# A change to a kernel

A Trainium2 kernel in raw Bass. Each change is traced through the code before it is run; then its result is given, and at the end why.

## The inputs

From the reference program:

~~~python
D_MODEL = 1024
BATCH = 1
SEQ = 512
DEPTH = 1
DEC_BATCH = 8
DEC_SEQ = 4
PAST_LEN = 256
PAGE_SIZE = 128
HEAD_DIM = 64
H_A = 4
DSA_PAIRS = ((128, 1), (512, 4), (2048, 16))
H_B_GROUP = 2
H_B = H_B_GROUP * len(DSA_PAIRS)
H_C = 6
W_A = H_A * HEAD_DIM
W_B = H_B * HEAD_DIM
W_C = H_C * HEAD_DIM
N_BRANCH = 3
MLSTM_CHUNK = 64
FORGET_BIAS = 3.0
MOBA_BLOCK = 256
MOBA_TOPK = 3
MOBA_QCHUNK = 64
REL_BUCKETS = 32
REL_MAX_DIST = 2048
D_FF = ((8 * D_MODEL + 3 * 256 - 1) // (3 * 256)) * 256
SPLIT_SIZES = (W_A, W_A, W_A, W_A, H_A, H_A, W_B, W_B, W_B, W_C, W_C, W_C, N_BRANCH * D_MODEL)
N_IN = sum(SPLIT_SIZES)
SPLIT_IDX = [int(i) for i in np.cumsum(SPLIT_SIZES)[:-1]]
EPS = 1e-6
kernel_name = 'hybrid_mlstm_dilated_moba_decoder_step'
~~~

The reference program's inputs, by name, type and shape:

~~~text
x_prompt: float32 [1, 512, 1024]
x_sample: float32 [8, 4, 1024]
state_mlstm_C: float32 [1, 8, 4, 64, 64]
state_mlstm_n: float32 [1, 8, 4, 64]
state_mlstm_m: float32 [1, 8, 4]
cache_dsa_kv1: float32 [1, 8, 128, 2, 2, 64]
cache_dsa_kv2: float32 [1, 8, 256, 2, 2, 64]
cache_dsa_kv3: float32 [1, 8, 256, 2, 2, 64]
cache_moba_k: float32 [1, 20, 128, 6, 64]
cache_moba_v: float32 [1, 20, 128, 6, 64]
page_table: int32 [8, 2]
norm_mix: float32 [1, 1024]
w_in: float32 [1, 1024, 6408]
b_if: float32 [1, 8]
mlstm_gain: float32 [1, 256]
rel_bias: float32 [32, 12]
w_br_a: float32 [1, 256, 1024]
w_br_b: float32 [1, 384, 1024]
w_br_c: float32 [1, 384, 1024]
w_out: float32 [1, 1024, 1024]
norm_ffn: float32 [1, 1024]
w_gate_up: float32 [1, 1024, 5632]
w_down: float32 [1, 2816, 1024]
norm_final: float32 [1024]
~~~

## The kernel

This version passes the check below. Parts that the changes do not touch are left out, as marked.

~~~python
from contextlib import ExitStack
import numpy as np
import concourse.bass as bass
from concourse import mybir
ALU = mybir.AluOpType
ACT = mybir.ActivationFunctionType
AXX = mybir.AxisListType.X
F32 = mybir.dt.float32
F32R = mybir.dt.float32r
P = 128
D = 1024
KD = D // P
TP, NB, TB = 512, 8, 4
TS = NB * TB
T = TP + TS
HALF = (256, T - 256)
NT = TP // P
HD = 64
# ... lines 19 to 23 left out
REV = 640
NEG = -1e30
EPS = 1e-6
SCALE = HD ** -0.5
HEADS = 12
# ... lines 29 to 46 left out
C_ID, C_CM, C_SM, C_BM, C_NM = 0, 128, 256, 288, 296
# ... lines 48 to 74 left out
        self.eng, self.sem, self.n = eng, sem, 0
# ... lines 76 to 81 left out
    def then(self, ins):
        self.do(ins)
        self.sync()
class Side:
    END = 1e9
    def __init__(self, *programs):
        self.programs = [[next(p, self.END), p] for p in programs]
    def until(self, time):
        while True:
            first = min(self.programs, key=lambda p: p[0])
            if first[0] > time:
                return
            first[0] = next(first[1], self.END)
def build(nc, I, O, X):
    with ExitStack() as ctx:
# ... lines 97 to 101 left out
        def sem(name):
            if name not in sems:
                sems[name] = ctx.enter_context(nc.semaphore(name))
            return sems[name]
        class Map:
            def __init__(self, at, size=None):
                self.at = at
                self.end = top - 64 if size is None else at + size
            def __call__(self, name, shape, dt=F32):
                n = 4 * int(np.prod(shape[1:]))
                assert self.at + n <= self.end, (name, self.at, n, self.end)
                t = nc.alloc_sbuf_tensor_at(name, shape, dt, offset=self.at)
                self.at += n + (-n % 64)
                return t
        keep = Map(low)
        con = keep("con", [P, C_W])
        ident = con[:, C_ID:C_ID + P]
        rowc = keep("rowc", [HA, R_W])
        vecs = keep("vecs", [P, 26])
        ones = keep("ones", [P, P])
        eps = keep("eps", [P, 1])
        one = keep("one", [P, 1])
# ... lines 124 to 141 left out
        a_b = a_a + 14720
        a_s = a_b + 12288
        qT = Map(a_q)("qT", [P, 8, T])
# ... lines 145 to 153 left out
        va_tok = m("va_tok", [P, NT + 1, HA, HD + 1])
# ... lines 155 to 168 left out
        ssx = m("ssx", [P, NT + 1])
# ... lines 170 to 172 left out
        rb = m("rb", [33, HEADS])
# ... lines 174 to 185 left out
        hA = m("hA", [P, NT + 1, HA, HD])
        C0n = m("C0n", [P, NB, 2, HD + 1])
        QpA = m("QpA", [P, 2, NB, TS])
# ... lines 189 to 201 left out
        m = Map(a_k + 5 * TB4, 3 * TB4)
        kws = m("kws", [TS, HA * HD])
        hsq = m("hsq", [P, (NT + 1) * HA, HD])
        zp = Map(sq_at)("zp", [P, 2, TP])
        m = Map(a_b, 12288)
# ... lines 207 to 221 stand in the diff
        m = Map(a_v)
        y_hi, y_lo = (m(n, [P, 8, T], F32R) for n in ("y_hi", "y_lo"))
        mg_hi = m("mg_hi", [P, KD, T], F32R)
        mt = m("mt", [P, 2, T])
        mg_lo = Map(a_q)("mg_lo", [P, KD, T], F32R)
        m = Map(region)
# ... lines 228 to 232 left out
        acc = ctx.enter_context(nc.psum_tensor("acc", [P, 8, 512], F32))
# ... lines 234 to 247 left out
        n_proj = len(blocks)
# ... lines 249 to 282 left out
        holder, before = {}, {}
# ... lines 284 to 336 left out
        def products(pe, side, w, x_hi, x_lo, kx=0, part=None, late=False):
# ... lines 338 to 387 left out
        def store_tok(pool, t):
            pool.wait_ge(sem("tok_done"), 2 * t + 2)
            prompt, sample = token_place(t)
# ... lines 391 to 393 left out
            if name[1] == "b":
# ... lines 395 to 399 left out
                pool.dma_start(dst, sample).then_inc(done, 16)
            else:
# ... lines 402 to 405 left out
                pool.dma_start(dst, sample).then_inc(done, 16)
# ... lines 407 to 418 left out
            widths.append(off)
# ... lines 420 to 427 stand in the diff
            return Sb[:, u % 2, 0:widths[u]] if u < ND else Sc[:, (u - ND) % 5, 0:widths[u]]
# ... lines 429 to 436 stand in the diff
            ring_count.append((ring_count[n - 4] if n >= 4 else 0) + (16 if q < 3 else 256))
        def ring_tiles(what, q):
            n = ring_order.index((what, q))
# ... lines 440 to 445 stand in the diff
        def x_pair(b):
# ... lines 447 to 452 stand in the diff
                def beside():
                    yield 2.6
                    sp.wait_ge(sem("rstd_done"), 2)
                    for h in range(HA):
                        p = par(h)
                        sp.dma_start(C0n[p:p + HD, :, h // 2, 0:HD], I["state_mlstm_C"][0, :, h].rearrange("b k v -> k b v")).then_inc(sem("st_in"), 16)
                        sp.dma_start(C0n[p:p + HD, :, h // 2, HD], I["state_mlstm_n"][0, :, h].rearrange("b k -> k b"),
                                     allow_slow_non_contiguous=True).then_inc(sem("st_in"), 16)
                    for g in range(3):
                        yield 4 + g
                        n = LW[g]
                        sp.dma_start(o_skv[g][0, :, 0:n - TB].rearrange("b w s h d -> b (w s h d)"),
                                     caches[g][0, :, TB:n].rearrange("b w s h d -> b (w s h d)")).then_inc(sem("moved_up"), 16)
# ... lines 466 to 472 stand in the diff
                        if n < 4:
                            sp.wait_ge(sem("o_mm"), len(segs))
                            sp.wait_ge(sem("new4"), 2)
                            sp.wait_ge(sem("v_stored"), 32 * 6)
                        else:
                            was, qq = ring_order[n - 4]
# ... lines 479 to 485 stand in the diff
                            src = caches[q].rearrange("o b (c p) s h d -> p (o b c) s (h d)", p=P)
                            sp.dma_start(ring[n % 4][:, 0:c, :], src[:, :, s, :]).then_inc(ring_in[n % 4], 16)
                        else:
                            cache = I["cache_moba_k"] if what == "k" else I["cache_moba_v"]
                            for m, page in enumerate(pages):
                                src = cache[0, bass.ds(page, 1)].rearrange("o p h d -> p (o h d)")
                                sp.dma_start(ring[n % 4][:, m, :], src[:, P * (q - 3):P * (q - 2)]).then_inc(ring_in[n % 4], 16)
                        if n == 3:
                            sp.wait_ge(sem("rev_out"), 16)
                            for head in range(HEADS):
# ... lines 496 to 498 left out
                                src = bass.AP(X["rev"].tensor, REV * head + TP - 1 - w,
# ... lines 500 to 502 left out
                side = Side(beside())
                sp.dma_start(con[:, C_ID:C_ID + P], X["con"][:, C_ID:C_ID + P]).then_inc(sem("con_in"), 16)
                for i in (0, 1, NT, 2, 3):
                    if i < NT:
                        sp.dma_start(x_tok[:, i, :], I["x_prompt"][0, P * i:P * (i + 1), :]).then_inc(sem(f"x_in{i}"), 16)
# ... lines 508 to 512 left out
                sp.dma_start(con[:, P:C_W], X["con"][:, P:C_W]).then_inc(sem("masks_in"), 16)
# ... lines 514 to 517 left out
                sp.dma_start(scan[:, :, :], X["scan"]).then_inc(sem("row_in"), 16)
                sp.dma_start(rowc[:, :], X["rowc"]).then_inc(sem("row_in"), 16)
                sp.dma_start(oh[:, :, :], X["oh"]).then_inc(sem("oh_in"), 16)
                sp.dma_start(rb[0:32, :], I["rel_bias"]).then_inc(sem("oh_in"), 16)
# ... lines 522 to 525 left out
                for i in range(NT + 1):
                    sp.wait_ge(sem("y_left"), i + 1)
                    sp.wait_ge(sem("y_right"), i + 1)
                    if i < NT:
                        sp.dma_start(o_yp[0, P * i:P * (i + 1), :], o_st[:, i, :]).then_inc(sem("y_stored"), 16)
                    else:
                        sp.dma_start(o_ys.rearrange("b t d -> (b t) d"), o_st[0:TS, i, :]).then_inc(sem("y_stored"), 16)
                sp.wait_ge(sem("moved_up"), 48)
                sp.wait_ge(sem("y_stored"), 16 * (NT + 1))
# ... lines 535 to 551 stand in the diff
                                        ALU.mult).then_inc(sem("xg_made"), 1)
# ... lines 553 to 563 stand in the diff
                    pool.dma_start(tab_d[2 * g:2 * g + 2, :], tab[0:2, g, :]).then_inc(sem("tab_out"), 16)
# ... lines 565 to 569 left out
                pool.dma_start(o_sm.rearrange("o b h -> (o h) b"), m_row[:, TP + TB - 1:T:TB],
# ... lines 571 to 598 left out
                bias_tiles(TTc[:, :, :], 6, sem("ttc_in"))
# ... lines 600 to 614 stand in the diff
                        st.then(nc.gpsimd.tensor_tensor(mt[:, 0, :], mt[:, 0, :], gated_part(k, c), ALU.add))
                    nc.gpsimd.nop().then_inc(sem("mg_done"), 1)
# ... lines 617 to 622 left out
            @blk.tensor
# ... lines 624 to 630 stand in the diff
                        n = P if i < NT else TS
                        pe.wait_ge(sem("diag_done"), i + 1)
                        out = acc[:, 6, P * i:P * i + n] if i < NT else acc[:, 7, 64:64 + TS]
                        nc.tensor.matmul(out, ones[0:n, :], diag[0:n, i, 0:n], start=True, stop=True).then_inc(sem("rstd_mm"), 1)
# ... lines 635 to 641 stand in the diff
                        if n >= 2:
                            pe.wait_ge(sem("tab_ev"), 2 * (n - 1))
                        heads = rb[:, 2 * (kind - 1):2 * kind] if kind else rb[:, 6:HEADS]
# ... lines 645 to 648 left out
                def turn():
                    for t, w in enumerate(turns):
# ... lines 651 to 654 left out
                        src = turned_from(t)
# ... lines 656 to 660 left out
                        nc.tensor.transpose(acc[0:TS, 2, 0:P], src[:, TP:T], ident).then_inc(sem("tok_tr"), 1)
                def mlstm():
# ... lines 663 to 770 left out
                def turn_p(n):
# ... lines 772 to 775 left out
                    src = scores_in(u)
# ... lines 777 to 789 left out
                def attention():
                    for u in range(ND + 1):
                        for c in range(3):
                            if u < ND:
                                yield unit_time(u, (1 + c) / 16)
                                scores(unit_segs[u][c])
                        for c in range(3):
                            if u >= 1:
                                yield T_DIL + u + (5, 8, 12)[c] / 16
                                turn_p(unit_segs[u - 1][c])
                                yield T_DIL + u + (7, 11, 15)[c] / 16
                                outputs(unit_segs[u - 1][c])
                    for c in range(NU - ND + 3):
                        u = ND + c
                        if u < NU:
                            yield unit_time(u, 0)
                            scores(unit_segs[u][0])
                        if 3 <= c:
                            yield unit_time(u, 0.25)
                            outputs(unit_segs[u - 3][0])
                        if 2 <= c < NU - ND + 2:
                            yield unit_time(u, 0.75)
                            turn_p(unit_segs[u - 2][0])
                def sample():
# ... lines 814 to 820 left out
                    def turn_k(n):
# ... lines 822 to 825 left out
                        tiles, done, count = ring_tiles("k", q)
# ... lines 827 to 834 left out
                    for n in range(6 * NB):
                        m, b = divmod(n, NB)
                        q = Q_ORDER[m]
                        yield T_SA + T_QK + n * D_QK
# ... lines 839 to 841 left out
                        if b == 0:
# ... lines 843 to 849 stand in the diff
                    for half in range(2):
                        ins = nc.tensor.matmul(acc[:, 6 + half, 0:HALF[half]], ones[:, :], two(ssq, half), start=True, stop=True)
                    ins.then_inc(sem("ssq_mm"), 1)
                def sample_outputs():
                    yield T_SA + T_P
                    pe.wait_ge(sem("p4"), 1)
                    for c in range(6):
                        ins = nc.tensor.transpose(acc[:, 3 + c // 4, P * (c % 4):P * (c % 4 + 1)],
                                                  S4[:, c // 2, P * (c % 2):P * (c % 2 + 1)], ident)
# ... lines 859 to 886 stand in the diff
                        ins = nc.tensor.transpose(x_bank(k, i // 2)[:, P * (i % 2):P * (i % 2 + 1)],
                                                  x_tok[:, i, P * k:P * (k + 1)], ident)
# ... lines 889 to 892 left out
                nc.tensor.transpose(acc[:, 7, 0:26], vrow[:, :], ident[0:26, 0:26]).then_inc(sem("v_tr"), 1)
# ... lines 894 to 905 left out
                side = Side(rstd_rows(), bias_rows(), turn(), mlstm(), attention(), sample(), sample_outputs(), second_norm())
# ... lines 907 to 912 left out
                def tile_split(w):
                    if w == 0:
                        return first_tile
# ... lines 916 to 922 stand in the diff
                        return lambda half, k: pe.wait_ge(sem("h2_lo_done"), k + 1)
# ... lines 924 to 957 left out
            def _(act):
                a = Steps(act, sem("act_step"))
                def rstd_rows():
                    yield 0.1
                    act.wait_ge(sem("h_lo_done"), KD + 4)
                    for b in (4, 5):
                        nc.scalar.copy(*x_pair(b)).then_inc(sem("xt_act"), 1)
                    squares(3), squares(NT)
                    nc.scalar.activation(ssx[:, :], ssx[:, :], ACT.Sqrt, bias=eps[:, :], scale=1.0 / D).then_inc(sem("std_done"), 1)
                    yield 1.3
                    act.wait_ge(sem("rstd_mm"), NT + 1)
                    nc.scalar.copy(rstd[:, 0:TP], acc[:, 6, :]).then_inc(sem("rstd_done"), 1)
                    nc.scalar.copy(rstd[:, TP:T], acc[:, 7, 64:64 + TS]).then_inc(sem("rstd_done"), 1)
                def bias_rows():
                    for n, kind in enumerate((1, 2, 3, 0)):
# ... lines 973 to 975 left out
                        nc.scalar.copy(tab[0:m, n, 0:512], acc[0:m, b, 0:512]).then_inc(sem("tab_ev"), 1)
# ... lines 977 to 983 stand in the diff
                        name, i = kinds[w]
                        if t in k_stores and k_stores.index(t) >= 2:
                            n = k_stores.index(t)
# ... lines 987 to 990 left out
                        src, ssrc = acc[:, 2, 0:TP], acc[0:TS, 2, 0:P]
                        if name == "va":
                            src = src.rearrange("p (i h d) -> p i h d", h=2, d=HD)
                            ssrc = ssrc.rearrange("p (h d) -> p h d", d=HD)
                        else:
                            src = src.rearrange("p (i c) -> p i c", c=P)
                        nc.scalar.copy(pr, src).then_inc(sem("tok_done"), 1)
                        yield w + 1 + 13 / 16
                        act.wait_ge(sem("tok_tr"), 2 * t + 2)
                        nc.scalar.copy(sa, ssrc).then_inc(sem("tok_done"), 1)
                def mlstm():
# ... lines 1002 to 1004 left out
                    nc.scalar.activation(rB[:, :], rB[:, :], ACT.Ln, bias=one[0:HA, :]).then_inc(sem("ln_done"), 1)
# ... lines 1006 to 1014 left out
                    for h in range(HA):
                        yield 4.1 + 0.2 * h
                        act.wait_ge(sem("g_mm"), h + 1)
                        nc.scalar.copy(G[:, h, :], acc[:, 4 + h, :]).then_inc(sem("g_ev"), 1)
# ... lines 1019 to 1021 left out
                    for u in range(HA * NT):
                        h, i = divmod(u, NT)
# ... lines 1024 to 1030 stand in the diff
                            nc.scalar.copy(zp[p:p + HD, h % 2, :], kT[p:p + HD, h // 2, 0:TP]).then_inc(sem("zp_in"), 1)
                        yield T_ML + h + (-0.1, 0.12, 0.24, 0.36)[i]
# ... lines 1033 to 1049 left out
                    nc.scalar.activation(rs[:, :], rs[:, :], ACT.Sqrt, bias=eps[:, :], scale=1.0 / HD).then_inc(sem("rs_std"), 1)
# ... lines 1051 to 1079 left out
                def attention():
# ... lines 1081 to 1115 left out
                def sample():
                    for n in range(6 * NB):
                        yield T_SA + T_QK + (n - 0.5) * D_QK
                        act.wait_ge(sem("kt_tr"), n + 1)
                        if n >= 2:
                            act.wait_ge(sem("qk4"), n - 1)
                        w = P * NC4[Q_ORDER[n // NB]]
# ... lines 1123 to 1143 stand in the diff
                            yield w + 1.2
                            act.wait_ge(sem("mg_done"), k + 1)
                            nc.scalar.activation(mg_hi[:, k, :], mt[:, 0, :], ACT.Copy, scale=0.5).then_inc(sem("mg_hi_done"), 1)
                    for k in range(KD):
                        yield n_merge + k + 1.03
                        act.wait_ge(acc_ev, sum_at[n_merge + k] + 2)
                        nc.scalar.activation(h_hi[:, k, :], xT[:, k, :], ACT.Copy, scale=vecs[:, 8 + k:9 + k]).then_inc(sem("h2_hi_done"), 1)
                        if k >= 2:
                            act.wait_ge(sem("ssq2_done"), k - 1)
                        nc.scalar.activation(sq[:, k % 2, :], xT[:, k, :], ACT.Square).then_inc(sem("sq2_done"), 1)
                def feed():
# ... lines 1155 to 1159 left out
                    for w in range(n_wout, n_gu):
# ... lines 1161 to 1167 left out
                        else:
                            k = 2 * j + r - 2
                            act.wait_ge(sem("s_done"), k + 1)
                            nc.scalar.copy(s_hi[:, k, :], gx[:, r - 2, :]).then_inc(sem("s_hi_done"), 1)
# ... lines 1172 to 1188 left out
                                             scale=vecs[:, k:k + 1]).then_inc(sem("h_hi_done"), 1)
                act.dma_start(vrow[0:8, :], I["norm_mix"].rearrange("o (k p) -> (o k) p", p=P)).then_inc(sem("vec_in"), 16)
# ... lines 1191 to 1201 stand in the diff
                act.wait_ge(sem("xs_tr"), 1)
                nc.scalar.copy(xT[:, :, TP:T], acc[:, 7, 0:KD * TS].rearrange("p (k n) -> p k n", n=TS)).then_inc(sem("xs_ev"), 1)
# ... lines 1204 to 1206 left out
                side = Side(rstd_rows(), bias_rows(), turn(), mlstm(), attention(), gates(), sample(), sample_softmax(), merge(), feed())
# ... lines 1208 to 1214 left out
                nc.scalar.activation(rt[:, 0:NT], acc[:, 7, 0:NT], ACT.Sqrt, bias=eps[:, :], scale=1.0 / D).then_inc(sem("rt_std"), 1)
# ... lines 1216 to 1223 left out
            def _(dve):
                v = Steps(dve, sem("dve_step"))
                def evac(w, half):
                    if w < n_proj:
                        name, i = kinds[w]
                        idx, src, ready = summed(w, half)
# ... lines 1230 to 1253 left out
                    elif w < n_merge and info[w][0] == "gate":
                        _, j, r = info[w]
                        idx, src, ready = summed(w, half)
# ... lines 1257 to 1265 left out
                    elif w < n_merge:
                        k = info[w][1]
                        g, n = gs[(k // 2) % 2], k % 2
                        for c in ((0,) if half == 0 else (1, 2)):
# ... lines 1270 to 1274 left out
                            for hf in range(2):
                                idx, src, ready = summed(w, 2 * c + hf)
# ... lines 1277 to 1281 left out
                    elif w < n_wout:
                        k = w - n_merge
                        idx, src, ready = summed(w, half)
# ... lines 1285 to 1291 left out
                    elif w < n_gu:
# ... lines 1293 to 1301 left out
                        idx, src, ready = summed(w, half)
# ... lines 1303 to 1305 left out
                        if half == 1 and r >= 2:
                            dve.wait_ge(acc_ev, idx + 1)
                            v.then(nc.vector.tensor_tensor(gx[:, r - 2, :], gx[:, r - 2, :], sg[:, r - 2, :], ALU.mult))
                            nc.vector.nop().then_inc(sem("s_done"), 1)
                    else:
# ... lines 1311 to 1314 left out
                        idx, src, ready = summed(w, half)
                        dve.wait_ge(mm_done, ready)
                        nc.vector.tensor_tensor(two(xT[:, k, :], half), src, two(xT[:, k, :], half), ALU.add).then_inc(acc_ev, 1)
# ... lines 1318 to 1326 left out
                def feed():
                    for k in range(KF):
                        yield n_wout + 4 * (k // 2) + 3 + k % 2 + 0.26
                        dve.wait_ge(sem("s_hi_done"), k + 1)
# ... lines 1331 to 1340 stand in the diff
                            yield w + 1 + (0.35 if w + 1 < n_merge else 0.1)
                            dve.wait_ge(sem("mg_hi_done"), k + 1)
                            nc.vector.scalar_tensor_tensor(mg_lo[:, k, :], mt[:, 0, :], 0.5, mg_hi[:, k, :].bitcast(F32),
                                                           ALU.mult, ALU.subtract).then_inc(sem("mg_lo_done"), 1)
                def rstd_rows():
                    yield 0.5
                    dve.wait_ge(sem("std_done"), 1)
                    v.then(nc.vector.reciprocal(ssx[:, :], ssx[:, :]))
                    for i in range(NT + 1):
                        nc.vector.tensor_scalar(diag[:, i, :], ident, ssx[:, i:i + 1], None, ALU.mult).then_inc(sem("diag_done"), 1)
                    dve.wait_ge(sem("rstd_done"), 2)
                def mlstm():
# ... lines 1353 to 1358 left out
                    nc.vector.nop().then_inc(sem("f_ready"), 1)
# ... lines 1360 to 1413 left out
                    for h in range(HA):
# ... lines 1415 to 1417 left out
                        for i in range(NT):
# ... lines 1419 to 1430 left out
                            nc.vector.tensor_tensor(PT[:, A_OFF[i]:A_OFF[i] + n], acc[:, 3 + u % 3, 0:n],
# ... lines 1432 to 1438 stand in the diff
                        v.do(nc.vector.tensor_copy(
                            bass.AP(at.tensor, at.offset, [at.ap[0], [TS + TB, NB], [1, TB]]),
                            qT[p:p + HD, h // 2, TP:T].rearrange("p (b t) -> p b t", t=TB)))
                    v.sync()
                    nc.vector.nop().then_inc(sem("qp_done"), 1)
# ... lines 1444 to 1466 left out
                    o = oA[:, :].rearrange("p (h c) -> p h c", c=HD + 1)
# ... lines 1468 to 1474 stand in the diff
                    dve.wait_ge(sem("dc_mm"), 1)
                    v.then(nc.vector.tensor_scalar(dcy[:, :, :], acc[:, 3, 0:2 * NB].rearrange("p (a b) -> p a b", b=NB), -1.0, None, ALU.mult))
                    for h in range(HA):
# ... lines 1478 to 1483 left out
                        nc.vector.nop().then_inc(sem("vb_done"), 1)
# ... lines 1485 to 1493 left out
                        nc.vector.nop().then_inc(sem("cn_done"), 1)
# ... lines 1495 to 1547 left out
                def attention():
# ... lines 1549 to 1574 left out
                def sample():
                    yield T_SA + 0.1
                    dve.wait_ge(sem("tok_done"), 2 * len(turns))
# ... lines 1578 to 1584 stand in the diff
                    v.sync()
                    nc.vector.nop().then_inc(sem("q4"), 1)
                    yield T_SA + 1.6
                    dve.wait_ge(sem("new_mm"), 1)
                    dve.wait_ge(sem("mask_in"), 16 * HEADS)
                    dve.wait_ge(sem("masks_in"), 16)
                    new = S4[:, :, 2 * P:2 * P + TS]
                    v.then(nc.vector.tensor_copy(nb4[:, :, :], S4[:, :, 2 * P:2 * P + TB]))
                    v.then(nc.vector.tensor_tensor(new, acc[:, 2, 0:3 * TS].rearrange("p (g n) -> p g n", n=TS),
                                                   con[:, C_NM:C_NM + TS].unsqueeze(1).broadcast_to([P, 3, TS]), ALU.add))
                    v.then(nc.vector.tensor_tensor(new.rearrange("p g (b t) -> p g b t", t=TB), new.rearrange("p g (b t) -> p g b t", t=TB),
                                                   nb4[:, :, :].unsqueeze(2).broadcast_to([P, 3, NB, TB]), ALU.add))
                def queries():
                    for m, q in enumerate(Q_ORDER):
# ... lines 1599 to 1605 stand in the diff
                            p = HD * h
                            c = HD * half + TS * h
                            at = Qpad[p:p + HD, half, 0, c:c + 1]
                            v.do(nc.vector.tensor_copy(
                                bass.AP(at.tensor, at.offset, [at.ap[0], [P + TB, NB], [1, TB]]),
                                qT[p:p + HD, 2 + q, TP:T].rearrange("p (b t) -> p b t", t=TB)))
# ... lines 1612 to 1627 stand in the diff
                    v.then(nc.vector.reciprocal(dn4[:, 0:3], dn4[:, 0:3]))
# ... lines 1629 to 1644 stand in the diff
                    for k in range(KD):
                        dve.wait_ge(sem("h_hi_done"), KD * half + 2 * (k // 2) + 2)
                        sl = slice(HB * half, HB * (half + 1))
                        nc.vector.scalar_tensor_tensor(h_lo[:, k, sl], x_bank(k, half), vecs[:, k:k + 1],
                                                       h_hi[:, k, sl].bitcast(F32), ALU.mult, ALU.subtract).then_inc(sem("h_lo_done"), 1)
# ... lines 1650 to 1660 left out
                nc.vector.tensor_tensor(h_lo[:, :, TP:T], xg[:, :, :], h_hi[:, :, TP:T].bitcast(F32),
                                        ALU.subtract).then_inc(sem("xs_lo"), 1)
                x_kept(2)
                x_kept(3)
# ... lines 1665 to 1671 stand in the diff
                        split_lo(dve, w + 1)
                    side.until(w + 0.5)
                    evac(w, 0)
                    side.until(w + 1)
# ... lines 1676 to 1693 left out
def kernel(**inputs):
# ... lines 1695 to 1698 left out
    arrays.update(con=wide_constants(), rowc=row_constants(), scan=scan_constants(), oh=bias_selectors())
# ... lines 1700 to 1704 left out
    aps["rev"] = nc.dram_tensor("rev", (P, HEADS * REV), F32, kind="Internal").ap()
# ... lines 1706 to 1708 left out
~~~

## The check

Each version is built for the chip and then run in the instruction-level simulator with its race detector on. The run must end, and the outputs must be finite and agree with the reference within bounds. A version can fail by a data race, a semaphore race, a deadlock, NaN or inf, wrong values, a read of memory that it has not written, or a refusal by the build. The simulator fills memory that was never written with NaN and refuses most reads of bytes that still belong to an earlier tile.

## Change 1, to the kernel above

~~~diff
--- before.py
+++ after.py
@@ -207,15 +207,13 @@
         Qpad = m("Qpad", [P, 2, NB, P])
         vn = m("vn", [TS, HEADS * HD])
         kTn = m("kTn", [P, 6, TS])
-        m = Map(a_b, 8192)
-        PT4 = m("PT4", [P, 3, 2, P])
-        PTn = m("PTn", [TS, 3, P])
         Qs = Map(a_k + 6 * TB4, 2 * TB4)("Qs", [P, 6, 2 * TS])
         ring = [Map(a_v)("ring0", [P, 16, P]), Map(a_v + 8192)("ring1", [P, 16, P]),
                 Map(a_v + 16384)("ring2", [P, 16, P]), Map(a_s)("ring3", [P, 16, P])]
         KTs = Map(a_s + 8192, 2048)("KTs", [P, 2, 256])
         m = Map(a_s + 10240)
         S4 = m("S4", [P, 3, 2 * P + TS])
+        PTn = m("PTn", [TS, 3, P])
         nb4 = m("nb4", [P, 3, TB])
         mx4 = m("mx4", [P, 4])
         dn4 = m("dn4", [P, 4])
@@ -420,8 +418,8 @@
         T_DIL, T_BLK = 18, 27
         T_ML, T_MS = 8, 12
         T_SA = 33
-        T_QK, D_QK = 0.95, 0.055
-        T_P, D_PV = 4.35, 0.17
+        T_QK, D_QK = 1.45, 0.048
+        T_SM, T_P, D_PV = 3.9, 5.05, 0.055
         def unit_time(u, part):
             return T_DIL + u + part if u < ND else T_BLK + (u - ND + part) / 4
         def scores_in(u):
@@ -429,8 +427,10 @@
         def bias_of(h, c0, w):
             return (TTb[:, h] if h < 6 else TTc[:, h - 6])[:, c0:c0 + w]
         NC4 = (1, 2, 2, 2, 2, 2)
-        Q_ORDER = (3, 0, 4, 1, 5, 2)
-        ring_order = [(what, q) for what in "kv" for q in Q_ORDER]
+        Q_ORDER = (1, 3, 0, 4, 2, 5)
+        V_ORDER = (3, 0, 1, 4, 2, 5)
+        ring_order = [("k", q) for q in Q_ORDER] + [("v", q) for q in V_ORDER]
+        pv = [(3, 0), (0, 0), (3, 1), (1, 0), (4, 0), (1, 1), (4, 1), (2, 0), (5, 0), (2, 1), (5, 1)]
         ring_in = [sem(f"ring_in{i}") for i in range(4)]
         ring_count = []
         for n, (_, q) in enumerate(ring_order):
@@ -440,6 +440,12 @@
             return ring[n % 4], ring_in[n % 4], ring_count[n]
         def gated_part(k, c):
             return mt[:, c, :] if c < 2 else sq[:, k % 2, :]
+        Y_LAST = 8
+        Y_PART = (0, 1, 2, 3, Y_LAST, 4, 5, 6, 7)
+        def y_part(t, n):
+            if n == Y_LAST:
+                return t[:, 2:8, TP:T]
+            return t[:, n, 0:T if n < 2 else TP]
         HB = HALF[0]
         def x_bank(k, half):
             return acc[:, 4 * half + k // 2, HB * (k % 2):HB * (k % 2 + 1)]
@@ -447,6 +453,8 @@
             return (xT[:, 2 * (b % 4):2 * (b % 4) + 2, HB * (b // 4):HB * (b // 4 + 1)],
                     acc[:, b, :].rearrange("p (k n) -> p k n", n=HB))
         A_OFF = (0, 512, 896, 1152)
+        SET = {name: n + 1 for n, name in enumerate(("ones", "eps", "one", "zp_even", "zp_odd", "rb", "ssx", "va", "qpa", "ha",
+                                                     "qpad", "qs", "s4"))}
         with nc.Block() as blk:
             @blk.sync
             def _(sp):
@@ -466,7 +474,7 @@
                     yield T_BLK + 1
                     pages = [sp.value_load(I["page_table"][n // 2:n // 2 + 1, n % 2:n % 2 + 1], min_val=0, max_val=19)
                              for n in range(16)]
-                    when = (0.4, 0.41, 0.42, 0.43, 1.5, 1.95, 2.4, 2.85, 3.3, 3.6, 4.75, 5.0)
+                    when = (0.4, 0.41, 0.42, 0.43, 1.95, 2.35, 2.75, 3.1, 3.5, 3.85, 5.3, 5.4)
                     for n, time in enumerate(when):
                         yield T_SA + time
                         what, q = ring_order[n]
@@ -479,7 +487,7 @@
                             if was == "k":
                                 sp.wait_ge(sem("kt_tr"), NB * (n - 3))
                             else:
-                                sp.wait_ge(sem("o4"), n - 9)
+                                sp.wait_ge(sem("o4"), 2)
                         s = "kv".index(what)
                         if q < 3:
                             c = NB * LW[q] // P
@@ -535,17 +543,16 @@
             @blk.gpsimd
             def _(pool):
                 st = Steps(pool, sem("pool_step"))
-                st.then(nc.gpsimd.memset(ones[:, :], 1.0))
-                st.then(nc.gpsimd.memset(eps[:, :], EPS))
-                st.then(nc.gpsimd.memset(one[:, :], 1.0))
-                nc.gpsimd.nop().then_inc(sem("one_set"), 1)
-                st.then(nc.gpsimd.memset(zp[HD:P, 0, :], 0.0))
-                st.then(nc.gpsimd.memset(zp[0:HD, 1, :], 0.0))
-                nc.gpsimd.nop().then_inc(sem("zp_zero"), 1)
-                nc.gpsimd.memset(rb[32:33, :], 1.0).then_inc(sem("rb_one"), 1)
-                pool.wait_ge(sem("rb_one"), 1)
-                nc.gpsimd.memset(ssx[:, :], 1.0).then_inc(sem("ssx_set"), 1)
-                pool.wait_ge(sem("ssx_set"), 1)
+                def set_to(ap, value, name):
+                    nc.gpsimd.memset(ap, value).then_inc(sem("pool_set"), 1)
+                    pool.wait_ge(sem("pool_set"), SET[name])
+                set_to(ones[:, :], 1.0, "ones")
+                set_to(eps[:, :], EPS, "eps")
+                set_to(one[:, :], 1.0, "one")
+                set_to(zp[HD:P, 0, :], 0.0, "zp_even")
+                set_to(zp[0:HD, 1, :], 0.0, "zp_odd")
+                set_to(rb[32:33, :], 1.0, "rb")
+                set_to(ssx[:, :], 1.0, "ssx")
                 pool.wait_ge(sem("vecs_done"), 1)
                 pool.wait_ge(sem("xs_ev"), 1)
                 nc.gpsimd.tensor_tensor(xg[:, :, :], xT[:, :, TP:T], vecs[:, 0:KD].unsqueeze(2).broadcast_to([P, KD, TS]),
@@ -553,11 +560,9 @@
                 pool.wait_ge(sem("xs_lo"), 1)
                 pool.wait_ge(sem("x_tr"), 8)
                 pool.wait_ge(sem("rstd_done"), 2)
-                nc.gpsimd.memset(va_tok[:, :, :, HD:HD + 1], 1.0).then_inc(sem("va_one"), 1)
-                pool.wait_ge(sem("va_one"), 1)
-                nc.gpsimd.memset(QpA[:, :, :, :], 0.0).then_inc(sem("qpa_zero"), 1)
-                pool.wait_ge(sem("qpa_zero"), 1)
-                nc.gpsimd.memset(hA[:, NT], 0.0).then_inc(sem("ha_zero"), 1)
+                set_to(va_tok[:, :, :, HD:HD + 1], 1.0, "va")
+                set_to(QpA[:, :, :, :], 0.0, "qpa")
+                set_to(hA[:, NT], 0.0, "ha")
                 pool.wait_ge(sem("tab_ev"), 8)
                 tab_d = X["tab"].rearrange("o (h u) -> (o h) u", u=REV)
                 for g in range(3):
@@ -600,15 +605,12 @@
                 for t in tb[4:]:
                     store_tok(pool, t)
                 pool.wait_ge(sem("s_used"), ND * 3)
-                st.then(nc.gpsimd.memset(Qpad[:, :, :, :], 0.0))
-                nc.gpsimd.nop().then_inc(sem("qpad_zero"), 1)
+                set_to(Qpad[:, :, :, :], 0.0, "qpad")
                 pool.wait_ge(sem("s_used"), len(segs))
                 pool.wait_ge(sem("new4"), 2)
-                st.then(nc.gpsimd.memset(Qs[:, :, :], 0.0))
-                nc.gpsimd.nop().then_inc(sem("qs_zero"), 1)
+                set_to(Qs[:, :, :], 0.0, "qs")
                 pool.wait_ge(sem("o_mm"), len(segs))
-                st.then(nc.gpsimd.memset(S4[0:HD, 0, 0:P], NEG))
-                nc.gpsimd.nop().then_inc(sem("s4_low"), 1)
+                set_to(S4[0:HD, 0, 0:P], NEG, "s4")
                 for k in range(KD):
                     for c in (1, 2):
                         pool.wait_ge(sem("gated"), 3 * k + c + 1)
@@ -624,7 +626,7 @@
             def _(pe):
                 def rstd_rows():
                     yield 1.5
-                    pe.wait_ge(sem("ssx_set"), 1)
+                    pe.wait_ge(sem("pool_set"), SET["ssx"])
                     pe.wait_ge(sem("xt_dve"), 6)
                     pe.wait_ge(sem("xt_act"), 2)
                     for i in range(NT + 1):
@@ -635,7 +637,7 @@
                 def bias_rows():
                     yield 2.1
                     pe.wait_ge(sem("oh_in"), 32)
-                    pe.wait_ge(sem("rb_one"), 1)
+                    pe.wait_ge(sem("pool_set"), SET["rb"])
                     pe.wait_ge(sem("rstd_done"), 2)
                     for n, kind in enumerate((1, 2, 3, 0)):
                         yield 2.15 + 0.25 * n
@@ -843,7 +845,8 @@
                             pe.wait_ge(sem("qpad_done"), m + 1)
                         w = P * NC4[q]
                         nc.tensor.matmul(acc[:, 3 + q % 3, 2 * P - w:2 * P], Qpad[:, q // 3, b, :], KTs[:, n % 2, 0:w],
-                                         start=m % 2 == 0 and b == 0, stop=m % 2 == 1 and b == NB - 1).then_inc(sem("qk4"), 1)
+                                         start=b == 0 and q % 3 not in [o % 3 for o in Q_ORDER[:m]],
+                                         stop=b == NB - 1 and q % 3 not in [o % 3 for o in Q_ORDER[m + 1:]]).then_inc(sem("qk4"), 1)
                 def second_norm():
                     yield n_wout + 0.6
                     pe.wait_ge(sem("ssq2_done"), KD)
@@ -859,28 +862,32 @@
                     for g in range(3):
                         ins = nc.tensor.transpose(acc[0:TS, 5, P * g:P * (g + 1)], S4[:, g, 2 * P:2 * P + TS], ident)
                     ins.then_inc(sem("pt4"), 1)
-                    yield T_SA + T_P + 0.15
+                    yield T_SA + T_P + 0.05
                     pe.wait_ge(sem("ptn_ev"), 1)
                     pe.wait_ge(sem("kt_ev"), 6 * NB)
                     for q in range(6):
-                        r = HD * (q // 3)
-                        nc.tensor.matmul(acc[:, 7, HD * q:HD * (q + 1)], vn[:, P * q:P * (q + 1)], PTn[:, q % 3, r:r + HD],
-                                         start=q == 0, stop=False, skip_group_check=True)
-                    pe.wait_ge(sem("pt4_ev"), 2)
-                    for m, q in enumerate(Q_ORDER):
+                        half, g = divmod(q, 3)
+                        nc.tensor.matmul(acc[HD * half:HD * (half + 1), 7, P * g:P * (g + 1)], PTn[:, g, HD * half:HD * (half + 1)],
+                                         vn[:, P * q:P * (q + 1)], start=g == 0, stop=False, skip_group_check=True)
+                    for j, (q, c) in enumerate(pv):
                         tiles, done, count = ring_tiles("v", q)
                         half, g = divmod(q, 3)
                         for b in range(NB):
-                            yield T_SA + T_P + 0.2 + (m + b / NB) * D_PV
+                            if b % 4 == 0:
+                                yield T_SA + T_P + 0.06 + (j + b / NB) * D_PV
                             if b == 0:
                                 pe.wait_ge(done, count)
-                            out = acc[:, 7, HD * q:HD * (q + 1)].rearrange("p (h n) -> p h n", h=2)[:, :, TB * b:TB * (b + 1)]
-                            for c in range(NC4[q]):
-                                p4 = PT4[:, g, 2 - NC4[q] + c, HD * half:HD * (half + 1)].rearrange("p (h n) -> p h n", h=2)
-                                ins = nc.tensor.matmul(out, tiles[:, NC4[q] * b + c, :], p4[:, :, TB * b:TB * (b + 1)],
-                                                       start=False, stop=m == 5 and b == NB - 1 and c == NC4[q] - 1,
-                                                       skip_group_check=True)
-                        ins.then_inc(sem("o4"), 1)
+                                pe.wait_ge(sem("pp_done"), j + 1)
+                            ins = nc.tensor.matmul(acc[:, 7, P * g:P * (g + 1)], Qpad[:, half, b, :], tiles[:, NC4[q] * b + c, :],
+                                                   start=False, stop=j == len(pv) - 1 and b == NB - 1, skip_group_check=True)
+                        ins.then_inc(sem("pv_mm"), 1)
+                        if c == NC4[q] - 1:
+                            nc.tensor.nop().then_inc(sem("o4"), 1)
+                    yield T_SA + T_P + 0.1 + len(pv) * D_PV
+                    pe.wait_ge(sem("ob_ev"), 1)
+                    for g in range(3):
+                        ins = nc.tensor.transpose(acc[:, 3, P * g:P * (g + 1)], S4[:, g, 0:P], ident)
+                    ins.then_inc(sem("ob_tr"), 1)
                 def x_turned(i, ks):
                     pe.wait_ge(sem(f"x_in{i}"), 16)
                     for k in ks:
@@ -916,7 +923,8 @@
                     if w == 1:
                         return lambda half, k: k or pe.wait_ge(sem("xt_dve"), 3 + half)
                     if info.get(w, ("",))[0] == "br":
-                        return lambda half, k: pe.wait_ge(sem("y_lo_done"), k + 1)
+                        return lambda half, k: pe.wait_ge(sem("y_lo_done"), Y_PART.index(Y_LAST if half and k >= 2 else k) + 1
+                                                          if k < 4 else Y_PART.index(k) + 1)
                     if w == n_merge:
                         return lambda half, k: pe.wait_ge(sem("mg_lo_done"), k + 1)
                     if w == n_wout:
@@ -977,7 +985,7 @@
                         nc.scalar.copy(tab[0:m, n, 512:REV], acc[0:m, b + 1, 0:REV - 512]).then_inc(sem("tab_ev"), 1)
                 def turn():
                     yield 4
-                    act.wait_ge(sem("va_one"), 1)
+                    act.wait_ge(sem("pool_set"), SET["va"])
                     for t, w in enumerate(turns):
                         yield w + 1 + 8 / 16
                         act.wait_ge(sem("tok_tr"), 2 * t + 1)
@@ -1024,7 +1032,7 @@
                         if i == 0:
                             yield T_ML + h - 0.3
                             act.wait_ge(acc_ev, sum_at[5])
-                            act.wait_ge(sem("zp_zero"), 1)
+                            act.wait_ge(sem("pool_set"), SET["zp_odd"])
                             if h >= 2:
                                 act.wait_ge(sem("a_s"), NT * (h - 1))
                             p = par(h)
@@ -1123,21 +1131,21 @@
                         nc.scalar.copy(KTs[:, n % 2, 0:w], acc[:, 6 + n % 2, 0:w]).then_inc(sem("kt_ev"), 1)
                 def sample_softmax():
                     for g in range(3):
-                        yield T_SA + T_P - 0.3 + 0.05 * g
+                        yield T_SA + T_SM + 0.45 + 0.05 * g
                         act.wait_ge(sem("mx4"), 1)
                         nc.scalar.activation(S4[:, g, :], S4[:, g, :], ACT.Exp, bias=mx4[:, g:g + 1],
                                              accum_out=dn4[:, g:g + 1]).then_inc(sem("e4"), 1)
-                    yield T_SA + T_P + 0.1
-                    act.wait_ge(sem("pt4"), 1)
-                    nc.scalar.copy(PT4[:, 0:2, :, :].rearrange("p g c n -> p (g c n)"), acc[:, 3, :]).then_inc(sem("pt4_ev"), 1)
+                    yield T_SA + T_P + 0.08 + len(pv) * D_PV
+                    act.wait_ge(sem("pv_mm"), len(pv))
+                    nc.scalar.copy(S4[:, :, 0:P], acc[:, 7, 0:3 * P].rearrange("p (g n) -> p g n", n=P)).then_inc(sem("ob_ev"), 1)
                 def merge():
-                    yield n_proj + 11.6
+                    yield T_SA + T_P + 0.09 + len(pv) * D_PV
                     act.wait_ge(sem("o4"), 6)
-                    for k in range(8):
-                        if k >= 2:
-                            yield n_proj + 11.7
+                    for n in Y_PART:
+                        if n == Y_LAST:
+                            yield T_SA + T_P + 0.2 + len(pv) * D_PV
                             act.wait_ge(sem("y4"), 2)
-                        nc.scalar.copy(y_hi[:, k, :], qT[:, k, :]).then_inc(sem("y_hi_done"), 1)
+                        nc.scalar.copy(y_part(y_hi, n), y_part(qT, n)).then_inc(sem("y_hi_done"), 1)
                     for w in range(n_proj, n_merge):
                         if info[w][0] == "br":
                             k = info[w][1]
@@ -1191,11 +1199,11 @@
                 act.dma_start(vrow[8:16, :], I["norm_ffn"].rearrange("o (k p) -> (o k) p", p=P)).then_inc(sem("vec_in"), 16)
                 act.dma_start(vrow[16:24, :], I["norm_final"].rearrange("(k p) -> k p", p=P)).then_inc(sem("vec_in"), 16)
                 act.dma_start(vrow[24:26, :], I["mlstm_gain"].rearrange("o (k p) -> (o k) p", p=P)).then_inc(sem("vec_in"), 16)
-                act.wait_ge(sem("one_set"), 1)
+                act.wait_ge(sem("pool_set"), SET["one"])
                 nc.scalar.activation(spare[:, :], one[:, :], ACT.Sqrt)
                 act.wait_ge(sem("v_tr"), 1)
                 nc.scalar.copy(vecs[:, :], acc[:, 7, 0:26]).then_inc(sem("vecs_done"), 1)
-                act.wait_ge(sem("ssx_set"), 1)
+                act.wait_ge(sem("pool_set"), SET["ssx"])
                 squares(0)
                 act.wait_ge(sem("vecs_done"), 1)
                 x_hi(0)
@@ -1331,10 +1339,11 @@
                         nc.vector.tensor_tensor(s_lo[:, k, :], gx[:, k % 2, :], s_hi[:, k, :].bitcast(F32),
                                                 ALU.subtract).then_inc(sem("s_lo_done"), 1)
                 def merge():
-                    for k in range(8):
-                        yield n_proj + (11.75 if k < 4 else 12.02)
-                        dve.wait_ge(sem("y_hi_done"), k + 1)
-                        nc.vector.tensor_tensor(y_lo[:, k, :], qT[:, k, :], y_hi[:, k, :].bitcast(F32), ALU.subtract).then_inc(sem("y_lo_done"), 1)
+                    for i, n in enumerate(Y_PART):
+                        yield T_SA + T_P + (0.12 if n < 2 else 0.2) + len(pv) * D_PV
+                        dve.wait_ge(sem("y_hi_done"), i + 1)
+                        nc.vector.tensor_tensor(y_part(y_lo, n), y_part(qT, n), y_part(y_hi, n).bitcast(F32),
+                                                ALU.subtract).then_inc(sem("y_lo_done"), 1)
                     for w in range(n_proj, n_merge):
                         if info[w][0] == "br":
                             k = info[w][1]
@@ -1432,7 +1441,7 @@
                                                     W[:, u % 2, 0:n], ALU.mult).then_inc(sem("pt_done"), 1)
                     yield T_MS + 0.02
                     normal_a(HA - 1)
-                    dve.wait_ge(sem("qpa_zero"), 1)
+                    dve.wait_ge(sem("pool_set"), SET["qpa"])
                     for h in range(HA):
                         p = par(h)
                         at = QpA[p:p + HD, h // 2, 0, 0:1]
@@ -1468,7 +1477,7 @@
                     v.then(nc.vector.scalar_tensor_tensor(den[0:TS, 0:HA], o[:, :, HD], -1.0, o[:, :, HD], ALU.mult, ALU.max))
                     v.then(nc.vector.tensor_tensor(den[0:TS, 0:HA], den[0:TS, 0:HA], e_m[0:TS, 16:20], ALU.max))
                     v.then(nc.vector.reciprocal(den[0:TS, 0:HA], den[0:TS, 0:HA]))
-                    dve.wait_ge(sem("ha_zero"), 1)
+                    dve.wait_ge(sem("pool_set"), SET["ha"])
                     v.then(nc.vector.tensor_tensor(hA[0:TS, NT], o[:, :, 0:HD], den[0:TS, 0:HA].unsqueeze(2).broadcast_to([TS, HA, HD]), ALU.mult))
                     nc.vector.nop().then_inc(sem("oa_read"), 1)
                     yield T_MS + 1.6
@@ -1578,7 +1587,7 @@
                     nc.vector.tensor_copy(kTn[:, :, :], kT[:, 2:8, TP:T]).then_inc(sem("new4"), 1)
                     nc.vector.tensor_copy(vn[:, :], v_tok[0:TS, NT, :]).then_inc(sem("new4"), 1)
                     yield T_SA + 0.4
-                    dve.wait_ge(sem("qs_zero"), 1)
+                    dve.wait_ge(sem("pool_set"), SET["qs"])
                     for h in range(2):
                         p = HD * h
                         v.do(nc.vector.tensor_copy(Qs[p:p + HD, :, TS * h:TS * (h + 1)], qT[p:p + HD, 2:8, TP:T]))
@@ -1599,7 +1608,7 @@
                         yield T_SA + 0.5 + (0.02 * m if m < 2 else m * NB * D_QK + 0.1)
                         half = q // 3
                         if m == 0:
-                            dve.wait_ge(sem("qpad_zero"), 1)
+                            dve.wait_ge(sem("pool_set"), SET["qpad"])
                         if m >= 2:
                             dve.wait_ge(sem("qk4"), NB * (m - 1))
                         for h in range(2):
@@ -1612,16 +1621,16 @@
                         v.sync()
                         nc.vector.nop().then_inc(sem("qpad_done"), 1)
                 def sample_softmax():
-                    yield T_SA + T_P - 0.6
+                    yield T_SA + T_SM
                     dve.wait_ge(sem("qk4"), 6 * NB)
-                    dve.wait_ge(sem("s4_low"), 1)
+                    dve.wait_ge(sem("pool_set"), SET["s4"])
                     v.then(nc.vector.tensor_tensor(S4[:, :, 0:2 * P], acc[:, 3:6, 0:2 * P], S4[:, :, 0:2 * P], ALU.add))
                     v.then(nc.vector.tensor_reduce(mx4[:, 0:3], S4[:, :, :], AXX, ALU.max))
                     v.then(nc.vector.tensor_reduce(mx4[0:HD, 3:4], mx4[0:HD, 0:3], AXX, ALU.max))
                     v.then(nc.vector.tensor_copy(mx4[0:HD, 0:3], mx4[0:HD, 3:4].broadcast_to([HD, 3])))
                     v.then(nc.vector.tensor_scalar(mx4[:, 0:3], mx4[:, 0:3], -1.0, None, ALU.mult))
                     nc.vector.nop().then_inc(sem("mx4"), 1)
-                    yield T_SA + T_P - 0.1
+                    yield T_SA + T_SM + 0.7
                     dve.wait_ge(sem("e4"), 3)
                     v.then(nc.vector.tensor_reduce(dn4[0:HD, 3:4], dn4[0:HD, 0:3], AXX, ALU.add))
                     v.then(nc.vector.tensor_copy(dn4[0:HD, 0:3], dn4[0:HD, 3:4].broadcast_to([HD, 3])))
@@ -1629,16 +1638,26 @@
                     nc.vector.tensor_tensor(S4[:, :, :], S4[:, :, :], dn4[:, 0:3].unsqueeze(2).broadcast_to([P, 3, 2 * P + TS]),
                                             ALU.mult).then_inc(sem("p4"), 1)
                 def sample_collect():
-                    yield T_SA + T_P + 0.1
+                    yield T_SA + T_P + 0.03
                     dve.wait_ge(sem("pt4"), 1)
                     nc.vector.tensor_copy(PTn[:, :, :].rearrange("p g n -> p (g n)"), acc[0:TS, 5, 0:3 * P]).then_inc(sem("ptn_ev"), 1)
-                    nc.vector.tensor_copy(PT4[:, 2, :, :].rearrange("p c n -> p (c n)"), acc[:, 4, 0:2 * P]).then_inc(sem("pt4_ev"), 1)
-                    yield T_SA + T_P + 0.25 + 6 * D_PV
-                    dve.wait_ge(sem("o4"), 6)
+                    for j, (q, c) in enumerate(pv):
+                        yield T_SA + T_P + 0.05 + (j - 1) * D_PV
+                        half, g = divmod(q, 3)
+                        if j >= 2:
+                            dve.wait_ge(sem("pv_mm"), j - 1)
+                        t = 2 * g + 2 - NC4[q] + c
+                        src = acc[:, 3 + t // 4, P * (t % 4) + HD * half:P * (t % 4) + HD * (half + 1)]
+                        at = Qpad[:, half, 0, HD * half:HD * half + 1]
+                        nc.vector.tensor_copy(bass.AP(at.tensor, at.offset, [at.ap[0], [TS, 2], [P + TB, NB], [1, TB]]),
+                                              src.rearrange("p (h b t) -> p h b t", h=2, t=TB)).then_inc(sem("pp_done"), 1)
+                def sample_back():
+                    yield T_SA + T_P + 0.15 + len(pv) * D_PV
+                    dve.wait_ge(sem("ob_tr"), 1)
                     for h in range(2):
                         p = HD * h
-                        nc.vector.tensor_copy(qT[p:p + HD, 2:8, TP:T],
-                                              acc[p:p + HD, 7, 0:6 * HD].rearrange("p (q n) -> p q n", n=HD)[:, :, TS * h:TS * (h + 1)]
+                        src = acc[p:p + HD, 3, 0:3 * P].rearrange("p (g f h n) -> p h f g n", f=2, h=2, n=TS)[:, h]
+                        nc.vector.tensor_copy(qT[p:p + HD, 2:8, TP:T].rearrange("p (f g) n -> p f g n", f=2), src
                                               ).then_inc(sem("y4"), 1)
                 dve.wait_ge(sem("vecs_done"), 1)
                 def x_lo(half):
@@ -1665,7 +1684,7 @@
                 x_lo(1)
                 x_kept(6)
                 x_kept(7)
-                side = Side(rstd_rows(), mlstm(), attention(), sample(), queries(), sample_softmax(), sample_collect(), merge(), feed())
+                side = Side(rstd_rows(), mlstm(), attention(), sample(), queries(), sample_softmax(), sample_collect(), sample_back(), merge(), feed())
                 for w in range(n_all):
                     side.until(w + 0.25)
                     if w + 1 < n_all:
~~~

### Trace

1. Hunks in diff order.
 - Layout: PT4 is removed; `PTn` moves to the map at a_s+10240, behind S4.
 - Timing constants, Q_ORDER and `ring_order` change, and V_ORDER, `pv`, `Y_PART`/`y_part` and `SET` are added.
 - sp: new times, and the v-slot wait becomes `sem("o4"), 2`.
 - gpsimd: all memsets go through `set_to` on one semaphore, pool_set.
 - PE: rstd and bias waits, qk start/stop flags, a new PV product into bank 7, an output transpose into bank 3, and y_lo waits.
 - ACT: va, zp, one and ssx waits, an `ob` copy from bank 7 to S4, y_hi by parts.
 - DVE: y_lo by parts, waits on pool_set, the P^T scatter into Qpad, `sample_back`.

2. pool_set. The calls run ones, eps, one, zp_even, zp_odd, rb, ssx, va, qpa, ha, qpad, qs, s4, and SET numbers them 1 to 13 in that order. `pool.wait_ge(sem("pool_set"), SET[name])` follows each memset, so the count never exceeds completed work. ACT waits for "zp_odd" (5), which covers zp_even (4). Each printed wait on one_set, zp_zero, rb_one, ssx_set, va_one, qpa_zero, ha_zero, qpad_zero, qs_zero or s4_low is replaced. That part is sound.

3. Space. PTn takes 3*128*4 = 1536 bytes and S4 3*288*4 = 3456, so nb4, mx4 and dn4 shift by 1536. Qpad, vn and kTn remain 8192+3072+768 = 12032 within 12288. Values of a_s and top are left out, so the tail total cannot be formed; the growth is small.

4. qk flags. Banks are 3+q%3 and the order 1,3,0,4,2,5 gives residues 1,0,0,1,2,2. Starts fall on q=1, 3 and 2, all of w=256. Does q=0 with w=128 ever start a bank? No: q=3 started bank 3 over all 256 columns. Halves alternate 0,1,0,1,0,1, so `dve.wait_ge(sem("qk4"), NB * (m - 1))` still frees the half used two trips ago.

5. Could those earlier query times lock DVE and PE? m=4 waits at 35.136 for n=23, which PE issues at 34.45+1.104 = 35.554. Evacuations stay one half-step behind; by the loop shape evac(34,1) falls at 35.0, before the wait. m=5 waits at 35.52 for n=31 at 35.938, after evac(35,0) at 35.5. No cycle appears in the printed lines.

6. Softmax. qk ends at 34.45+47*0.048 = 36.706, DVE starts at 36.9, Exp at 37.35, e4 wait at 37.6, p4 before PE's 38.05. The order agrees.

7. PV scatter. `[TS, 2], [P + TB, NB], [1, TB]` from column HD*half puts (h,b,t) at block b, column 64*half+32h+4b+t. `queries` wrote the same columns, rows by head; all 128 rows are now overwritten, and the other columns stay zero. j=0 and j=1 follow qk4 = 48 on DVE. pv halves run 1,0,1,0,...; trip j waits pv_mm ≥ j-1, which trip j-2 supplies: j=2 waits 1, j=10 waits 9. Source t = 2g+2-NC4+c: q=0 gives t=1, bank 3, column 128; q=5,c=1 gives t=5, bank 4. Both match the transposes.

8. Bank 7 flags. q=0 starts quadrants 0 and 1, q=3 starts quadrants 2 and 3, and g=1,2 find clear bits and overwrite. The Trainium skill's PSUM page limits clearing to the bank and the written quadrants, so neither start disturbs the other half. The 128-row products then accumulate over written elements. Earlier KT use of bank 7 is closed by `pe.wait_ge(sem("kt_ev"), 6 * NB)`.

9. Return path. ACT waits pv_mm 11, copies bank 7 to S4, PE transposes into bank 3, and DVE reads `(g f h n)` = 3*2*2*32 = 384 columns. Rows 64h.. hold head h, and f=half, g give q=3f+g. Bank 3's last pp read precedes pv_mm 11. Correct values result.

10. y parts. Index order 0,1,2,3,LAST,4..7. Half 1 with k=2 waits 5, the LAST part; half 0 waits 3; k=4 waits 6. ACT writes parts 0 to 3 before y4, DVE takes 0 and 1 at +0.12, then sample_back at +0.15, then the rest, so no cycle. y_hi over the ring follows pv_mm 11 on ACT. Which banks the first branch product uses is left out.

11. Ring slots. V tiles n=6..11 take slots 2,3,0,1,2,3. n=6..9 wait kt_tr 24, 32, 40, 48, the completed turns of n-4. n=10 (v,2) replaces (v,3) in slot 2 and n=11 (v,5) replaces (v,0) in slot 3. Counts: o4 becomes 1 after j=1 (q=0) and 2 after j=2 (q=3,c=1), so the number 2 fits both.

12. But what carries o4? `ins.then_inc(sem("pv_mm"), 1)` sits on the matmul, then `nc.tensor.nop().then_inc(sem("o4"), 1)` with no wait between. The printed vector and gpsimd nops follow a `then` or `sync`, or a wait; this one does not. The Trainium skill's PSUM page says a nop is a sequencer instruction: earlier instructions need only be dispatched, so its increment can fire while the matmul is in flight.

13. Who depends on that? ACT's `o4` 6 is covered by its earlier pv_mm 11 wait. sp at n=10 has nothing else: `sp.wait_ge(sem("o4"), 2)` and then the `dma_start` into ring[2]. The last matmuls of j=2 read `tiles[:, 2*b+1, :]` of that same slot. sp never waits on pv_mm, and PE's queue is 64 deep, so several of the eight products may still be pending. Read and DMA write are unordered.

14. n=11 overwrites slot 3, read by j=1. The count o4 = 2 comes after j=2's dispatch, which needed `pp_done` 3, and DVE's trip 2 waited pv_mm ≥ 1 only, that is j=0. So slot 3 too rests on the nops alone.

15. Weighing. Arithmetic, flags and counts hold in the printed lines. The one fault is the PE nop used as a completion signal before ring slots 2 and 3 are refilled. It would show first as a race between a matmul read and the DMA write. If the simulator lets a PE nop retire only after earlier matmuls, the version passes. The forecast is a data race, with moderate confidence.

Verdict before the run: it fails with a data race (chance of passing: 45 in 100).

### Result

The version failed with a data race.

~~~text
RaceCondition: Single-core race (core 0)
WRITE(ring2_126) without proper synchronization with prior op READ(ring2_126) which is PE instruction #2574, but this WRITE is only synchronized with PE instructions through #2562. The current op is SDMA packets on HWDGE queue of SP (qSPDynamicHW) engines 0,1,2,3,4,5,6,7,8,9,10,11,12,13,14,15 (#147 on engine 0).
Prior Instruction I-4329 :  PE Matmult wait:S[pp_done]>=3 out=[dt.float32@acc_set+3584:[[4096, 128], [1, 128]]] in=[dt.float32@ring2_126_set+128:[[2048, 128], [1, 128]], dt.float32@Qpad_120_set+1024:[[2048, 128], [1, 128]]] start_tensor_calc=False stop_tensor_calc=False tile_size=(128, 128) tile_position=(0, 0) 
Current Instruction I-733 :  SP DMACopy wait:S[o4]>=2 out=[dt.float32@ring2_126_set:[[2048, 128], [128, 16], [1, 128]]] in=[dt.float32@in_cache_dsa_kv3_set+128:[[256, 128], [32768, 16], [1, 128]]] queue=qSPDynamicHW mode=Copy oob_is_err=True cce_op=AluOpType.bypass single_packet=False ant_dge_precooked=True  update:S[ring_in2]+=16
~~~

## Trying a fix

Step 12 found this fault, and step 13 its victim: the SP copy waiting for S[o4]>=2 refills ring2_126 while matmul #2574 of trip j=2, which waited for pp_done 3, is unordered against it. The nop must follow the trip's own pv_mm count; mending it there serves slot 3 and every o4 waiter.

~~~diff
--- before.py
+++ after.py
@@ -883,4 +883,5 @@
                         ins.then_inc(sem("pv_mm"), 1)
                         if c == NC4[q] - 1:
+                            pe.wait_ge(sem("pv_mm"), j + 1)
                             nc.tensor.nop().then_inc(sem("o4"), 1)
                     yield T_SA + T_P + 0.1 + len(pv) * D_PV
~~~

At j=2 PE waits for pv_mm 3, carried by that trip's last matmul, before o4 reaches 2. Matmuls complete in order, so all reads of ring slots 2 and 3 precede the refills. PE waits only for matmuls it has already issued, so no cycle arises, and no count or space changes. The remaining risk is a second fault the race hid, in the return path or the first branch products, whose bank order rests on left-out lines. Chance of passing: 77 in 100.

The patched version passed the check.

The run confirms that the nop, held behind its own trip's `pv_mm`, orders the refills; the patched version was not run on a chip. The fault is cured with more order than needed. Of the six added waits, the one at j = 2 covers both slots. Each of the first five makes PE await its products before issuing the next trip's; the sixth, at j = 10, has no next trip. `sp.wait_ge(sem("o4"), 2)` could wait for `pv_mm` 3 instead.

## Why change 1 failed

The PSUM page of the Trainium skill gives the deciding rule: a nop waits only for earlier matmuls to be dispatched, so its increment is no completion signal.

Before the change, `ins.then_inc(sem("o4"), 1)` sat on the last matmul that read the slot, and matmuls complete in order.

By the page's rule a chip could load new V rows under a running product and give wrong values (not run).

The trace in hindsight. The forecast was right. Step 12 decided it; steps 13 and 14 named the DMA, both slots and the missing wait. Step 12's "follow a `then` or `sync`, or a wait" rests partly on unseen lines: those before the nops for `f_ready`, `vb_done` and `cn_done` are left out. Step 5's evac(34,1) at 35.0 also lies past the printed loop. Step 15's doubt about a PE nop retiring late is settled by the race. Slot 3, in step 14, is not named by the message.

To carry over. When a change moves a semaphore increment from a matmul to a nop behind it, find each DMA that refills an operand buffer on that count, and check that it also waits on an increment carried by the last matmul that reads the buffer or by a later one, or that the nop itself follows such a wait or an explicit drain.
